# A change to a kernel

A Trainium2 kernel in raw Bass for eight cores. Each change is traced through the code before it is run; then its result is given, and at the end why.

## The inputs

From the reference program:

~~~python
D_MODEL = 1024
BATCH = 8
SEQ = 4096
DEPTH = 2
PLE_DIM = 256
N_MIXERS = 2
N_GLA_LAYERS = (DEPTH + 1) // 2
N_SWA_LAYERS = DEPTH // 2
GLA_HEADS = 4
GLA_DK = D_MODEL // 2 // GLA_HEADS
GLA_DV = D_MODEL // GLA_HEADS
GLA_LOWRANK = 16
GLA_TAU = 16.0
GLA_CHUNK = 64
GLA_IN_COLS = 2 * GLA_HEADS * GLA_DK + 2 * GLA_HEADS * GLA_DV + GLA_LOWRANK
SWA_HEAD_DIM = 64
SWA_Q_HEADS = D_MODEL // SWA_HEAD_DIM
SWA_KV_HEADS = 4
SWA_WINDOW = 128
SWA_BLOCK = 128
SWA_IN_COLS = (SWA_Q_HEADS + 2 * SWA_KV_HEADS) * SWA_HEAD_DIM
D_FF = 4 * D_MODEL
DEEPNORM_ALPHA = (2.0 * DEPTH) ** 0.25
DEEPNORM_BETA = (8.0 * DEPTH) ** -0.25
LN_EPS = 1e-5
RMS_EPS = 1e-5
kernel_name = 'hybrid_gla_swa_sink_deepnorm'
def setup_inputs(seed: int = 0) -> dict:
    key = jax.random.key(seed)
    ks = jax.random.split(key, 22)
    nrm = jax.random.normal
    f32 = jnp.float32
    D = D_MODEL
    x = nrm(ks[0], (BATCH, SEQ, D), f32)
    p = nrm(ks[1], (DEPTH, BATCH, SEQ, PLE_DIM), f32)
    gla_w_in = nrm(ks[2], (N_GLA_LAYERS, D, GLA_IN_COLS), f32) * D ** -0.5
    gla_w_gk_up = nrm(ks[3], (N_GLA_LAYERS, GLA_LOWRANK, GLA_HEADS * GLA_DK), f32) * GLA_LOWRANK ** -0.5
    gla_b_gk = 0.1 * nrm(ks[4], (N_GLA_LAYERS, GLA_HEADS * GLA_DK), f32)
    gla_norm_g = 1.0 + 0.02 * nrm(ks[5], (N_GLA_LAYERS, GLA_DV), f32)
    gla_w_out = nrm(ks[6], (N_GLA_LAYERS, GLA_HEADS * GLA_DV, D), f32) * (GLA_HEADS * GLA_DV) ** -0.5 * DEEPNORM_BETA
    swa_w_qkv = nrm(ks[7], (N_SWA_LAYERS, D, SWA_IN_COLS), f32) * D ** -0.5
    swa_b_qkv = 0.02 * nrm(ks[8], (N_SWA_LAYERS, SWA_IN_COLS), f32)
    swa_sinks = 0.5 * nrm(ks[9], (N_SWA_LAYERS, SWA_Q_HEADS), f32)
    swa_w_out = nrm(ks[10], (N_SWA_LAYERS, SWA_Q_HEADS * SWA_HEAD_DIM, D), f32) * (SWA_Q_HEADS * SWA_HEAD_DIM) ** -0.5 * DEEPNORM_BETA
    swa_b_out = 0.02 * nrm(ks[11], (N_SWA_LAYERS, D), f32)
    mlp_w_up = nrm(ks[12], (DEPTH, D, D_FF), f32) * D ** -0.5
    mlp_w_down = nrm(ks[13], (DEPTH, D_FF, D), f32) * D_FF ** -0.5 * DEEPNORM_BETA
    ln1_g = 1.0 + 0.02 * nrm(ks[14], (DEPTH, D), f32)
    ln1_b = 0.02 * nrm(ks[15], (DEPTH, D), f32)
    ln2_g = 1.0 + 0.02 * nrm(ks[16], (DEPTH, D), f32)
    ln2_b = 0.02 * nrm(ks[17], (DEPTH, D), f32)
    ple_w_proj = nrm(ks[18], (DEPTH, PLE_DIM, D), f32) * PLE_DIM ** -0.5
    ple_w_gate = nrm(ks[19], (DEPTH, D, D), f32) * D ** -0.5
    ple_b_gate = 0.02 * nrm(ks[20], (DEPTH, D), f32)
    return {'x': x, 'p': p,
            'gla_w_in': gla_w_in, 'gla_w_gk_up': gla_w_gk_up, 'gla_b_gk': gla_b_gk,
            'gla_norm_g': gla_norm_g, 'gla_w_out': gla_w_out,
            'swa_w_qkv': swa_w_qkv, 'swa_b_qkv': swa_b_qkv, 'swa_sinks': swa_sinks,
            'swa_w_out': swa_w_out, 'swa_b_out': swa_b_out,
            'mlp_w_up': mlp_w_up, 'mlp_w_down': mlp_w_down,
            'ln1_g': ln1_g, 'ln1_b': ln1_b, 'ln2_g': ln2_g, 'ln2_b': ln2_b,
            'ple_w_proj': ple_w_proj, 'ple_w_gate': ple_w_gate, 'ple_b_gate': ple_b_gate}
~~~

## The kernel

This version passes the check below. Parts that the changes do not touch are left out, as marked.

~~~python
from contextlib import ExitStack
import numpy as np
import concourse.bass as bass
import concourse.mybir as mybir
from concourse.bass_utils import run_bass_kernel_spmd
F32 = mybir.dt.float32
BF16 = mybir.dt.bfloat16
AF = mybir.ActivationFunctionType
ALU = mybir.AluOpType
D = 1024
SEQ = 4096
NB = 8
G = 512
NT = G // 128
NG = SEQ // G
NJ = 2 * NG
UW = 4096
ALPHA = float((2.0 * 2) ** 0.25)
LN_EPS = 1e-5
RMS_EPS = 1e-5
GLA_TAU = 16.0
HALF_LN = -0.6931471805599453
QSCALE = float(128 ** -0.5)
SLOTS = 7
def _fm(W):
    K, M = W.shape
    kc, mc = K // 128, M // 128
    return np.ascontiguousarray(W.reshape(kc, 128, mc, 128).transpose(1, 2, 0, 3)).reshape(128, mc * kc * 128)
def _tm(W, width):
    K, M = W.shape
    kc, nh = K // 128, M // width
    return np.ascontiguousarray(W.reshape(kc, 128, nh, width).transpose(1, 2, 0, 3)).reshape(128, nh * kc * width)
def _hperm():
    cols = []
    for c in range(2):
        for j in range(4):
            for hd in (8 * c + j, 8 * c + 4 + j):
                cols.extend(range(hd * 64, hd * 64 + 64))
    return np.array(cols)
# ... lines 40 to 43 left out
UNITS = (L0_UNITS, L1_UNITS)
NU = L0_N + L1_N
SM_BGK, SM_BQ, SM_BK, SM_SNK, SM_ROW, SM_LNC = 0, 4, 12, 14, 22, 278
SM_W = SM_LNC + 64
# ... lines 48 to 51 left out
    hp = _hperm()
# ... lines 53 to 64 left out
    wpj = np.stack([_tm(f(inp["ple_w_proj"][l]), 512) for l in range(2)])
# ... lines 66 to 86 left out
def prep_core(x, p):
    T = x.shape[0]
    ng = T // G
    xt = np.ascontiguousarray(x.reshape(ng, G, 8, 128).transpose(0, 3, 2, 1)).reshape(ng, 128, 8 * G)
    pt = np.ascontiguousarray(p.reshape(2, ng, G, 2, 128).transpose(0, 1, 4, 3, 2)).reshape(2, ng, 128, 2 * G)
    return dict(x=np.ascontiguousarray(x), xt=xt, pt=pt)
def layer_of(j):
    return j // NG
def group_of(j):
    return j % NG
def on_act(kind, *key):
    if kind == "up":
        return key[1] % 4 != 3
    if kind == "tr":
        return key[2] % 2 == 1
    if kind == "nrm":
        return key[2] % 2 == 0
    if kind in ("v", "hp"):
        return key[1] % 2 == 0
    return key[1] % 2 == 1
HALVED = ("up", "tr", "nrm", "v", "hp", "hc", "ot")
def mlp_steps(j):
    out = [[("up", j, m)] for m in range(32)]
    for half in range(2):
        for uu in range(4):
            for t in range(NT):
                out.append([("dn", j, half, uu, t)])
    for t in range(1, NT):
        out[-NT + t].append(("rst", j, 2, t - 1))
    out[-2].append(("nrm", j, 2, 0))
    out[-1].append(("nrm", j, 2, 1))
    return out
def post_steps(j):
    out = [(("rst", j, 2, 3), 0), (("nrm", j, 2, 2), 0), (("nrm", j, 2, 3), 0)]
    for q in range(4):
        out.append((("tr", j, 2, q), 0.5 if q else 3.0))
        out.append((("res", j, 2, q), 0))
    late = []
    for t in range(NT):
        for half in range(2):
            out.append((("gt", j, t, half), 0.7 if t + half else 1.2))
            out += late
            late = [(("gb", j, t, half), 0)]
            if half and layer_of(j) == 0:
                late.append((("hc", j, t), 0))
            if half and layer_of(j) == 0 and t:
                out.append((("hp", j, t - 1), 0.3))
    out += late
    if j + 1 < NJ:
        out.append((("lp", j + 1), 0))
    if layer_of(j) == 0:
        out.append((("hp", j, NT - 1), 1.0))
    return out
def tail_steps(j, last_half):
    out = last_half
    out += [(("res", j, 1, 0), 0), (("nrm", j, 1, 3), 0), (("res", j, 1, 1), 0)]
    out += [(("tr", j, 1, q), 0.5 if q else 2.0) for q in range(4)]
    out += [(("res", j, 1, 2), 0), (("res", j, 1, 3), 0)]
    return out
def wo_steps(j, t):
    out = [(("wo", j, t, 0), 0.7), (("wo", j, t, 1), 0.7)]
    if t:
        out.insert(1, (("nrm", j, 1, t - 1), 0))
    out.append((("rst", j, 1, t), 0))
    return out
def pre0_steps(j):
# ... lines 153 to 160 left out
    out.append((("lh", j), 0))
    late = []
    for half in range(2):
        for t in range(NT):
            out += [(("ra", j, t, half), 0.6)] + late
            late = [(("rb", j, t, half), 0)]
    out += [(("kt", j, 0), 0), (("ab", j, 0), 1.0)] + late + [(("kh", j, 0), 1.0)]
    for t in range(NT):
        out += [(("c1", j, t), 1.2), (("c2", j, t), 0)]
        if t + 1 < NT:
            out += [(("kt", j, t + 1), 0), (("ab", j, t + 1), 1.2), (("kh", j, t + 1), 1.2)]
        else:
            out += [(("none",), 1.5)]
        out.append((("og", j, t), 0))
        if t:
            out += wo_steps(j, t - 1)
        out.append((("ot", j, t), 1.0 if t else 2.0))
    last = wo_steps(j, NT - 1)
    last[0] = (last[0][0], 1.5)
    return tail_steps(j, out + last)
def pre1_steps(j):
    out = [(("lh", j), 0)]
    out += [(("q1", j, cc), 0.6) for cc in range(8)]
    out += [(("k1", j, m), 0.6) for m in range(2)]
    out += [(("v1", j, t), 0.5) for t in range(NT)]
    out += [(("bo", j, t), 0) for t in range(NT)]
    nu = 2 * NT
    for u in range(nu + 1):
        if u < nu:
            out.append((("sc", j, u, 0), 0.9))
        if u >= 2:
            out.append((("vc", j, u - 2), 0))
        if u:
            out += [(("va", j, u - 1), 1.2), (("vb", j, u - 1), 0)]
        if u < nu:
            out.append((("sc", j, u, 1), 0.9))
        if u >= 4 and u % 2 == 0:
            if u == nu:
                out.append((("vc", j, nu - 1), 0))
            out += wo_steps(j, u // 2 - 2)
    out.append((("kv", j), 0))
    last = wo_steps(j, NT - 1)
    return tail_steps(j, out + last)
def woven(main, side, ahead):
    total = sum(gap for _, gap in side)
    rate = (len(main) - ahead) / total if total else 0
    out, at, due = [], 0, 0.0
    for step, gap in side:
# ... lines 209 to 216 left out
def pre_steps(j):
    return pre0_steps(j) if layer_of(j) == 0 else pre1_steps(j)
def whole_order():
    out = [("lx", 0), ("lx", 1)] + [s for s, _ in pre0_steps(0)]
    at = out.index(("v", 0, 2, 1))
    out.insert(at, ("lp", 0))
    casts = 0
    for j in range(NJ):
        side = []
        if j:
            side.append((("lx", j + 1), 0))
            side += post_steps(j - 1)
        if j + 1 < NJ:
            side += pre_steps(j + 1)
        else:
            side = side[1:]
        main = mlp_steps(j)
        if 2 <= j < 7:
            for at in (4, 16, 28, 40, 52):
                if casts < L1_N:
                    main[at].append(("bg", casts))
                    casts += 1
        out += woven(main, side, 3)
    assert casts == L1_N
    return out + [s for s, _ in post_steps(NJ - 1)]
def unit_of(step):
    kind, j = step[0], step[1] if len(step) > 1 else None
# ... lines 244 to 251 left out
    if kind in ("q", "k"):
# ... lines 253 to 259 left out
    if kind in ("k1", "v1"):
        return j, "kv0"
    return None
def block_id(unit):
    j, name = unit
    return UNITS[layer_of(j)][name.rstrip("0123456789")] + int(name.lstrip("abcdefghijklmnopqrstuvwxyz")) + (L0_N if layer_of(j) else 0)
def ring_plan(order):
    first, last = {}, {}
    for i, step in enumerate(order):
# ... lines 269 to 282 left out
    def __init__(self):
        self.value = {}
    def __call__(self, name, n):
        if n <= self.value.get(name, 0):
            return False
        self.value[name] = n
        return True
PE_SEMS = ["up", "dn", "tr", "gt", "pj", "hp", "gkl", "da", "v", "q", "k", "ra", "ab", "kh", "c1", "c2", "ot", "wo", "q1", "k1", "v1", "sc", "va"]
DVE_SEMS = ["ini", "up", "dn", "bst", "mv", "nmr", "nrm", "tr", "gt", "pj", "gb", "hc", "hp", "gkl", "db", "v", "q", "k", "rb", "ab", "sb", "sf", "og", "ot",
            "wo", "q1", "v1", "sc", "vd", "vc", "car"]
ACT_SEMS = ["ini", "relu", "up", "lnv", "rst", "nrm", "tr", "res", "gt", "hc", "hp", "da1", "da", "dx", "db", "v", "ra", "kt", "kh", "ssq", "lns", "c1", "ot", "k1", "sc", "vl", "vb"]
POOL_SEMS = ["ini", "rm", "res", "dc", "rb", "bo", "sc", "kv"]
def build_nc():
    order = whole_order()
    place, behind, first = ring_plan(order)
    first_at = {}
    for u, i in first.items():
# ... lines 300 to 316 left out
    def stores_before(u):
        return stored[u]
    number, count = {}, {}
    for step in order:
        names = [step]
        if step[0] in HALVED:
# ... lines 323 to 326 left out
    def N(kind, *key):
        return number.get((kind,) + key, 0)
    def evicted(kind, *key):
        if on_act(kind, *key):
            return "act_" + kind, N(kind + "A", *key)
        return "dve_" + kind, N(kind + "D", *key)
    dn_number = {}
    for step in order:
        if step[0] == "dn" and step[3] == 3:
            dn_number[step[1], step[2], step[4]] = len(dn_number) + 1
    def dn_count(j, half, t):
        return dn_number[j, half, t]
    lnr_uses = []
    for step in order:
# ... lines 341 to 346 left out
    x_d = nc.dram_tensor("x", [SEQ, D], F32, kind="ExternalInput").ap()
    xt_d = nc.dram_tensor("xt", [NG, 128, 8 * G], F32, kind="ExternalInput").ap()
    pt_d = nc.dram_tensor("pt", [2, NG, 128, 2 * G], F32, kind="ExternalInput").ap()
    ws_d = nc.dram_tensor("ws", [NU, 128, UW], F32, kind="ExternalInput").ap()
    wpj_d = nc.dram_tensor("wpj", [2, 128, 2048], F32, kind="ExternalInput").ap()
    lnr_d = nc.dram_tensor("lnr", [4, 128, 2 * D], F32, kind="ExternalInput").ap()
    bor_d = nc.dram_tensor("bor", [128, D], F32, kind="ExternalInput").ap()
    wgl_d = nc.dram_tensor("wgl", [128, 128], F32, kind="ExternalInput").ap()
    wgu_d = nc.dram_tensor("wgu", [16, 512], F32, kind="ExternalInput").ap()
    sm_d = nc.dram_tensor("small", [128, SM_W + 256], F32, kind="ExternalInput").ap()
    bgr_d = nc.dram_tensor("bgr", [128, 2 * D], F32, kind="ExternalInput").ap()
    y_d = nc.dram_tensor("y", [SEQ, D], F32, kind="ExternalOutput").ap()
    wsb_d = nc.dram_tensor("wsb", [NU, 128, UW], BF16).ap()
    h1_d = nc.dram_tensor("hmid", [SEQ, D], F32).ap()
    xt1_d = nc.dram_tensor("xtmid", [NG, 128, 8 * G], BF16).ap()
    bos_d = nc.dram_tensor("bos", [128, D], F32).ap()
    st = ExitStack()
    with st:
        def sb(name, shape, dt):
            return st.enter_context(nc.sbuf_tensor(name, shape, dt))
        h_tok = [sb(f"h{c}", [128, NT, D], F32) for c in range(2)]
        xT = [sb(f"xT{c}", [128, 8, G], BF16) for c in range(2)]
        NAR = 32
# ... lines 370 to 376 left out
        S_f = carry[:, 0:2048].bitcast(F32).rearrange("p (h e) -> p h e", h=4)
        S_b = carry[:, 2048:3072].rearrange("p (h e) -> p h e", h=4)
        kT = carry[:, 0:1280].rearrange("p (m t) -> p m t", m=2)
        v_sb = carry[:, 1280:3200].rearrange("p (t e) -> p t e", t=NT + 1)
        pT = sb("pT", [128, 2, G], BF16)
        wpj = sb("wpj_sb", [128, 2048], BF16)
# ... lines 383 to 391 left out
        mv = [sb(f"mv{c}", [128, NT, 2], F32) for c in range(2)]
        bst = [sb(f"bst{c}", [128, NT, 12], F32) for c in range(2)]
        lnv = [sb(f"lnv{c}", [128, NT], F32) for c in range(2)]
        rstd = [sb(f"rstd{c}", [128, NT], F32) for c in range(2)]
        nmr = [sb(f"nmr{c}", [128, NT], F32) for c in range(2)]
        ebl = sb("ebl", [128, 4, NT], F32)
        ssq = sb("ssq", [128, 4], F32)
        lns = sb("lns", [128, 4], F32)
        rinv = sb("rinv", [128, 4], F32)
        ps = [st.enter_context(nc.psum_tensor(f"ps{i}", [128, 512], F32)) for i in range(8)]
        psb = [p_[:].bitcast(BF16) for p_ in ps]
        S = {}
        for e, kinds in (("pe", PE_SEMS), ("dve", DVE_SEMS), ("act", ACT_SEMS), ("pool", POOL_SEMS)):
            for k in kinds:
                S[f"{e}_{k}"] = st.enter_context(nc.semaphore(f"{e}_{k}"))
# ... lines 407 to 409 left out
        for n in dma_names:
            S[n] = st.enter_context(nc.semaphore(n))
        A_Q, A_K, A_V, A_G, A_X, A_KH, A_KHT, A_A, A_OG, A_S, A_P = 0, 4, 8, 16, 24, 24, 26, 28, 30, 16, 8
        def blk(c, i, n=1):
            return ar[c][:, i * 512:(i + n) * 512]
        def xin(c, kc):
            return blk(c, A_X + kc)
        def gate(c, t):
            return blk(c, A_G + 2 * t, 2)
        def p_blk(c, u, kt, hl):
            return blk(c, A_P + (u % 4) * 4 + kt * 2 + hl)
        def heads(ap):
            return ap.rearrange("p (j i) -> p j i", j=4)
        def slot_of(step):
            return ring[place[unit_of(step)]]
        def load_of(step):
            return landed[unit_of(step)]
        def chain(j):
            return j % 2
        def ln_col(j, w):
            return SM_LNC + layer_of(j) * 32 + (w - 1) * 16
        def half_of(i):
            return slice(i * 512, (i + 1) * 512)
        def tile_of(t):
            return slice(t * 128, (t + 1) * 128)
        side = {}
        turn = 0
        for step in order:
            k = step[0]
            if k in ("tr", "hp", "gkl", "da", "v", "q", "k", "ra", "q1", "k1", "v1"):
                side[step] = 4 + turn % 4
                turn += 1
            elif k == "gt":
                turn += turn % 2
                side[step] = 4 + turn % 4
                turn += 2
            elif k in ("ab", "ot"):
                side[step] = 6
            elif k == "kh":
                side[step] = 7
            elif k in ("c1", "sc"):
                side[step] = 4
# ... lines 452 to 455 left out
        def bank_of(step):
            if step[0] == "up":
                return step[2] % 4
            if step[0] == "dn":
                return step[4]
            return side[step]
        def input_ready(j):
            return ("lx" if layer_of(j) == 0 else "lm") + str(chain(j)), 16 * (group_of(j) // 2 + 1)
        def hid_ready(j, m):
            return (("act_up", N("upA", j, m)), ("dve_up", N("upD", j, m)))
        def rows_ready(j, t):
            return f"lh{chain(j)}{t}", 16 * (j // 2 + 1)
        def normed(j, w):
            return N("trA", j, w, 3), N("trD", j, w, 2)
        last_gt = lambda j: N("gt", j, NT - 1, 1)
        with nc.Block() as block:
            @block.tensor
            def _(pe):
                due = Reached()
                empty = {b: ("dve_ini", 0) for b in range(8)}
                for step in order:
# ... lines 477 to 529 left out
                    elif kind == "gt":
# ... lines 531 to 538 left out
                        if due("dve_tr", d):
                            pe.wait_ge(S["dve_tr"], d)
                        for kc in range(8):
                            ins = pe.matmul(ps[b][:], lhsT=xT[c][:, kc, tile_of(t)], rhs=wt[:, half_of(kc)], start=(kc == 0), stop=(kc == 7))
                        ins.then_inc(S["pe_gt"], 1)
                        empty[b] = ("dve_gt", N(*step))
                        name, n = empty[b + 1]
                        if due(name, n):
                            pe.wait_ge(S[name], n)
                        if due("wpj", 16 * (layer_of(j) + 1)):
                            pe.wait_ge(S["wpj"], 16 * (layer_of(j) + 1))
                        if due("pT", 16 * N("lp", j)):
                            pe.wait_ge(S["pT"], 16 * N("lp", j))
                        for k2 in range(2):
                            ins = pe.matmul(ps[b + 1][:], lhsT=pT[:, k2, tile_of(t)], rhs=wpj[:, half_of(half * 2 + k2)], start=(k2 == 0), stop=(k2 == 1))
                        ins.then_inc(S["pe_pj"], 1)
                        empty[b + 1] = ("dve_pj", N("gb", j, t, half))
                    elif kind == "hp":
                        _, j, t = step
                        b = bank_of(step)
                        name, n = empty[b]
                        if due(name, n):
                            pe.wait_ge(S[name], n)
# ... lines 562 to 637 left out
                    elif kind == "kh":
# ... lines 639 to 645 left out
                        if due("act_kt", N("kt", j, t)):
                            pe.wait_ge(S["act_kt"], N("kt", j, t))
                        for hd in range(4):
                            ins = pe.transpose(psb[b][:, tile_of(hd)], blk(c, A_KHT + t % 2)[:, tile_of(hd)], identb[:])
                        ins.then_inc(S["pe_kh"], 1)
                        empty[b] = ("act_kh", N(*step))
                    elif kind == "c1":
                        _, j, t = step
                        c, b0 = chain(j), bank_of(step)
                        if due("dve_ab", N("ab", j, t)):
                            pe.wait_ge(S["dve_ab"], N("ab", j, t))
                        name, n = evicted("v", j, t, 1)
                        if due(name, n):
                            pe.wait_ge(S[name], n)
                        if due("dve_ini", 2):
                            pe.wait_ge(S["dve_ini"], 2)
                        if due("dve_sb", N(*step) - 1):
                            pe.wait_ge(S["dve_sb"], N(*step) - 1)
                        for half in range(2):
                            b = b0 + half
                            name, n = empty[b]
                            if due(name, n):
                                pe.wait_ge(S[name], n)
                            for q_ in range(2):
# ... lines 670 to 675 left out
                    elif kind == "c2":
                        _, j, t = step
                        c, b0 = chain(j), bank_of(step)
                        if due("act_kh", N("kh", j, t)):
                            pe.wait_ge(S["act_kh"], N("kh", j, t))
                        for half in range(2):
                            b = b0 + half
# ... lines 683 to 794 left out
            def _(dve):
# ... lines 796 to 803 left out
                dve.tensor_scalar(out=nbgk[:], in0=small[:, SM_BGK:SM_BGK + 4], scalar1=-1.0, scalar2=None, op0=ALU.mult).then_inc(S["dve_ini"], 1)
                xnb_free = {t: ("pe_tr", 0) for t in range(NT)}
                halves = 0
                for step in order:
# ... lines 808 to 832 left out
                    elif kind == "nrm":
# ... lines 834 to 838 left out
                        if not on_act(*step):
                            name, n = xnb_free[t]
                            if due(name, n):
                                dve.wait_ge(S[name], n)
                            dve.tensor_scalar(out=xnb[:, t, :], in0=h_tok[c][:, t, :], scalar1=mv[c][:, t, 0:1], scalar2=rstd[c][:, t:t + 1], op0=ALU.subtract, op1=ALU.mult).then_inc(S["dve_nrm"], 1)
                        xnb_free[t] = ("pe_tr", N("tr", j, w, 3))
                    elif kind == "tr" and not on_act(*step):
# ... lines 846 to 855 left out
                    elif kind == "gt":
# ... lines 857 to 859 left out
                        if due("bgb", 16 * (layer_of(j) + 1)):
                            dve.wait_ge(S["bgb"], 16 * (layer_of(j) + 1))
                        if due("pe_gt", N(*step)):
                            dve.wait_ge(S["pe_gt"], N(*step))
                        if t >= 2 and due("dve_gb", N("gb", j, t - 2, half)):
                            dve.wait_ge(S["dve_gb"], N("gb", j, t - 2, half))
                        dve.tensor_tensor(out=sg[:], in0=ps[b][:], in1=bgb[:, half_of(half)], op=ALU.add).then_inc(S["dve_gt"], 1)
                    elif kind == "gb":
                        _, j, t, half = step
                        c, b = chain(j), bank_of(("gt", j, t, half)) + 1
                        sg = fbuf[(t * 2 + half) % 4]
                        hs = h_tok[c][:, t, half_of(half)]
                        if due("act_gt", N("gt", j, t, half)):
                            dve.wait_ge(S["act_gt"], N("gt", j, t, half))
                        if due("pe_pj", N("gt", j, t, half)):
                            dve.wait_ge(S["pe_pj"], N("gt", j, t, half))
                        dve.scalar_tensor_tensor(out=sg[:], in0=sg[:], scalar=1.0, in1=ps[b][:], op0=ALU.add, op1=ALU.mult).then_inc(S["dve_pj"], 1)
                        if due("pool_res", N("res", j, 2, t)):
                            dve.wait_ge(S["pool_res"], N("res", j, 2, t))
                        if due("dve_pj", N(*step)):
                            dve.wait_ge(S["dve_pj"], N(*step))
                        dve.scalar_tensor_tensor(out=hs, in0=sg[:], scalar=0.5, in1=hs, op0=ALU.mult, op1=ALU.add).then_inc(S["dve_gb"], 1)
                    elif kind == "hc":
                        _, j, t = step
                        if not on_act(*step):
                            if due("dve_gb", N("gb", j, t, 1)):
                                dve.wait_ge(S["dve_gb"], N("gb", j, t, 1))
                            name, n = xnb_free[t]
                            if due(name, n):
# ... lines 889 to 891 left out
                    elif kind == "hp" and not on_act(*step):
                        _, j, t = step
                        b = bank_of(step)
                        if due("pe_hp", N(*step)):
                            dve.wait_ge(S["pe_hp"], N(*step))
                        dve.tensor_copy(out=xT[chain(j)][:, :, tile_of(t)], in_=psb[b].rearrange("p (k i) -> p k i", k=8)).then_inc(S["dve_hp"], 1)
                    elif kind == "gkl":
                        _, j = step
# ... lines 900 to 902 left out
                    elif kind == "db":
                        _, j, hd = step
                        X, E = fbuf[(hd % 2) * 2], fbuf[(hd % 2) * 2 + 1]
# ... lines 906 to 915 left out
                    elif kind == "q":
# ... lines 917 to 919 left out
                        if due("pe_q", N(*step)):
                            dve.wait_ge(S["pe_q"], N(*step))
                        dve.scalar_tensor_tensor(out=blk(chain(j), A_Q + hd), in0=ps[bank_of(step)][:], scalar=QSCALE, in1=fbuf[(hd % 2) * 2 + 1][:], op0=ALU.mult, op1=ALU.mult).then_inc(S["dve_q"], 1)
                    elif kind == "k":
                        _, j, hd = step
                        if due("pe_k", N(*step)):
                            dve.wait_ge(S["pe_k"], N(*step))
                        dve.tensor_tensor(out=blk(chain(j), A_K + hd), in0=ps[bank_of(step)][:], in1=fbuf[(hd % 2) * 2][:], op=ALU.mult).then_inc(S["dve_k"], 1)
                    elif kind == "rb":
                        _, j, t, half = step
                        sg = fbuf[(half * NT + t) % 4]
                        if due("act_ra", N("ra", j, t, half)):
                            dve.wait_ge(S["act_ra"], N("ra", j, t, half))
                        dve.scalar_tensor_tensor(out=sg[:], in0=sg[:], scalar=1.0, in1=ps[bank_of(("ra", j, t, half))][:], op0=ALU.add, op1=ALU.mult).then_inc(S["dve_rb"], 1)
                    elif kind == "ab":
                        _, j, t = step
                        if due("pool_ini", 2):
                            dve.wait_ge(S["pool_ini"], 2)
                        if due("pe_ab", N(*step)):
                            dve.wait_ge(S["pe_ab"], N(*step))
                        dve.tensor_tensor(out=heads(blk(chain(j), A_A + t % 2)), in0=heads(ps[bank_of(step)][:]), in1=mask2[:, 1:2, :].broadcast_to([128, 4, 128]), op=ALU.mult).then_inc(S["dve_ab"], 1)
                    elif kind == "c2":
                        _, j, t = step
# ... lines 943 to 945 left out
                        if due("pool_dc", N("dc", j, 3)):
                            dve.wait_ge(S["pool_dc"], N("dc", j, 3))
                        if due("dve_ini", 2):
                            dve.wait_ge(S["dve_ini"], 2)
                        if due("dve_sf", 2 * N(*step) - 2):
                            dve.wait_ge(S["dve_sf"], 2 * N(*step) - 2)
                        for hd in range(4):
                            ins = dve.scalar_tensor_tensor(out=S_b[:, hd, :], in0=S_f[:, hd, :], scalar=ebl[:, hd, t:t + 1], in1=ps[b0 + hd // 2][:, (hd % 2) * 256:(hd % 2) * 256 + 256], op0=ALU.mult, op1=ALU.add)
                        ins.then_inc(S["dve_sb"], 1)
                        if due("dve_sb", N(*step)):
                            dve.wait_ge(S["dve_sb"], N(*step))
                        for hd in range(4):
                            ins = dve.scalar_tensor_tensor(out=S_f[:, hd, :], in0=S_f[:, hd, :], scalar=ebl[:, hd, t:t + 1], in1=ps[b0 + hd // 2][:, (hd % 2) * 256:(hd % 2) * 256 + 256], op0=ALU.mult, op1=ALU.add)
                            if hd % 2 == 1:
                                ins.then_inc(S["dve_sf"], 1)
                    elif kind == "og":
                        _, j, t = step
                        c = chain(j)
                        b0 = bank_of(("c1", j, t))
                        if due("act_c1", N("c1", j, t)):
                            dve.wait_ge(S["act_c1"], N("c1", j, t))
                        if due("pool_rb", N("rb", j, t, 1)):
                            dve.wait_ge(S["pool_rb"], N("rb", j, t, 1))
                        if due("pe_ot", N("ot", j, t) - 1):
                            dve.wait_ge(S["pe_ot"], N("ot", j, t) - 1)
                        for hd in range(4):
                            cs = slice((hd % 2) * 256, (hd % 2) * 256 + 256)
# ... lines 973 to 975 left out
                    elif kind == "ot" and not on_act(*step):
# ... lines 977 to 980 left out
                        if due("pe_ot", N(*step)):
                            dve.wait_ge(S["pe_ot"], N(*step))
                        dve.tensor_copy(out=xT[c][:, :, tile_of(t)], in_=psb[bank_of(step)].rearrange("p (k i) -> p k i", k=8)).then_inc(S["dve_ot"], 1)
                    elif kind == "wo":
                        _, j, t, half = step
# ... lines 986 to 992 left out
                        if due("pool_bo", N("bo", j, t)):
                            dve.wait_ge(S["pool_bo"], N("bo", j, t))
                        dve.scalar_tensor_tensor(out=hs, in0=hs, scalar=ALPHA, in1=ps[b][:], op0=ALU.mult, op1=ALU.add).then_inc(S["dve_wo"], 1)
                        if due("dve_wo", N(*step)):
                            dve.wait_ge(S["dve_wo"], N(*step))
                        dve.bn_stats(out=bst[c][:, t, half * 6:(half + 1) * 6], in_=hs).then_inc(S["dve_bst"], 1)
                        halves += 1
                        if half == 1:
                            if due("dve_bst", halves):
                                dve.wait_ge(S["dve_bst"], halves)
                            dve.bn_aggr(out=mv[c][:, t, :], in_=bst[c][:, t, :]).then_inc(S["dve_mv"], 1)
                    elif kind == "q1":
                        _, j, cc = step
                        if due("pe_q1", N(*step)):
                            dve.wait_ge(S["pe_q1"], N(*step))
                        dve.tensor_scalar(out=blk(chain(j), cc), in0=ps[bank_of(step)][:], scalar1=small[:, SM_BQ + cc:SM_BQ + cc + 1], scalar2=0.125, op0=ALU.add, op1=ALU.mult).then_inc(S["dve_q1"], 1)
                    elif kind == "k1" and step == ("k1", NG, 0):
                        if due("dve_sf", 2 * N("c2", NG - 1, NT - 1)):
                            dve.wait_ge(S["dve_sf"], 2 * N("c2", NG - 1, NT - 1))
                        if due("pe_c2", N("c2", NG - 1, NT - 1)):
                            dve.wait_ge(S["pe_c2"], N("c2", NG - 1, NT - 1))
                        dve.memset(v_sb, 1.0).then_inc(S["dve_car"], 1)
                        dve.wait_ge(S["dve_car"], 1)
                        for i in (0, 2, 3, 5):
                            dve.memset(v_sb[:, 0, i * 64:(i + 1) * 64], 0.0)
                        dve.memset(kT[:, :, 0:128], 0.0).then_inc(S["dve_car"], 1)
                    elif kind == "v1":
# ... lines 1020 to 1028 left out
                        dve.tensor_tensor(out=v_sb[:, t + 1, :].rearrange("p (c a e) -> p c a e", c=2, a=3)[:, :, 0:3:2, :], in0=ps[bank_of(step)][:, 0:256].rearrange("p (c a e) -> p c a e", c=2, a=2),
                                          in1=small[:, SM_ROW:SM_ROW + 256].rearrange("p (c a e) -> p c a e", c=2, a=2), op=ALU.add).then_inc(S["dve_v1"], 1)
                    elif kind == "sc":
                        _, j, u, kt = step
# ... lines 1033 to 1035 left out
                        if due("act_sc", 2 * N(*step) - 1):
                            dve.wait_ge(S["act_sc"], 2 * N(*step) - 1)
                        dve.tensor_tensor(out=heads(pb), in0=heads(pb), in1=mask2[:, kt:kt + 1, :].broadcast_to([128, 4, 128]), op=ALU.mult).then_inc(S["dve_sc"], 1)
                    elif kind == "va":
                        _, j, u = step
# ... lines 1041 to 1059 left out
            def _(act):
# ... lines 1061 to 1066 left out
                for step in order:
# ... lines 1068 to 1152 left out
                    elif kind == "da":
                        _, j, hd = step
                        X = fbuf[(hd % 2) * 2]
# ... lines 1156 to 1171 left out
                    elif kind == "dc":
                        _, j, hd = step
                        X, E = fbuf[(hd % 2) * 2], fbuf[(hd % 2) * 2 + 1]
# ... lines 1175 to 1198 left out
                    elif kind == "kt":
# ... lines 1200 to 1207 left out
                        if due("pe_kh", N("kh", j, t) - 2):
                            act.wait_ge(S["pe_kh"], N("kh", j, t) - 2)
                        for hd in range(4):
                            ins = act.activation(out=blk(c, A_KHT + t % 2)[:, tile_of(hd)], in_=blk(c, A_K + hd)[:, tile_of(t)], func=AF.Copy, scale=ebl[:, hd, t:t + 1])
                        ins.then_inc(S["act_kt"], 1)
                    elif kind == "kh":
                        _, j, t = step
                        if due("pe_c2", N("c2", j, t) - 2):
                            act.wait_ge(S["pe_c2"], N("c2", j, t) - 2)
                        if due("pe_kh", N(*step)):
                            act.wait_ge(S["pe_kh"], N(*step))
                        act.copy(out=blk(chain(j), A_KH + t % 2), in_=psb[bank_of(step)][:, 0:512]).then_inc(S["act_kh"], 1)
                    elif kind == "c1":
                        _, j, t = step
# ... lines 1222 to 1224 left out
                        if due("dve_og", N("og", j, t) - 1):
                            act.wait_ge(S["dve_og"], N("og", j, t) - 1)
                        if due("pool_rb", N("rb", j, NT - 1, 1)):
                            act.wait_ge(S["pool_rb"], N("rb", j, NT - 1, 1))
                        for hd in range(4):
                            ins = act.activation(out=fbuf[hd][:, 0:256], in_=ps[b0 + hd // 2][:, (hd % 2) * 256:(hd % 2) * 256 + 256], func=AF.Square, accum_out=ssq[:, hd:hd + 1])
                        ins.then_inc(S["act_ssq"], 1)
                        if due("act_ssq", N(*step)):
                            act.wait_ge(S["act_ssq"], N(*step))
                        act.activation(out=lns[:], in_=ssq[:], func=AF.Ln, bias=RMS_EPS, scale=1.0 / 256.0).then_inc(S["act_lns"], 1)
                        if due("act_lns", N(*step)):
                            act.wait_ge(S["act_lns"], N(*step))
                        act.activation(out=rinv[:], in_=lns[:], func=AF.Exp, scale=-0.5, bias=HALF_LN).then_inc(S["act_c1"], 1)
                    elif kind == "ot" and on_act(*step):
                        _, j, t = step
                        c = chain(j)
                        if due("sx" + str(c), 16 * (j // 2)):
                            act.wait_ge(S["sx" + str(c)], 16 * (j // 2))
                        if due("pe_ot", N(*step)):
                            act.wait_ge(S["pe_ot"], N(*step))
                        act.copy(out=xT[c][:, :, tile_of(t)], in_=psb[bank_of(step)].rearrange("p (k i) -> p k i", k=8)).then_inc(S["act_ot"], 1)
                    elif kind == "k1":
                        _, j, m = step
# ... lines 1248 to 1254 left out
                    elif kind == "sc":
                        _, j, u, kt = step
                        c, b0 = chain(j), bank_of(step)
                        if u >= 4:
                            if due("pe_va", N("va", j, u - 4)):
                                act.wait_ge(S["pe_va"], N("va", j, u - 4))
                        if due("pe_sc", N(*step)):
                            act.wait_ge(S["pe_sc"], N(*step))
                        for hl in range(2):
                            act.activation(out=p_blk(c, u, kt, hl), in_=ps[b0 + hl][:], func=AF.Exp).then_inc(S["act_sc"], 1)
                    elif kind == "vb":
                        _, j, u = step
# ... lines 1267 to 1274 left out
            def _(pool):
                due = Reached()
                def cast_blocks(units):
                    for u in units:
                        slot = place[u]
                        if u in fresh:
                            pool.dma_start(out=ring[slot][:], in_=ws_d[block_id(u)]).then_inc(S[f"cast{slot}"], 16)
                def rows_next(turn):
                    if turn < len(lnr_uses):
                        if lnr_uses[turn][0] == "bo":
                            pool.dma_start(out=lnr[:, 0, :], in_=bos_d[:, :]).then_inc(S["lnr"], 16)
                        else:
                            _, j, w = lnr_uses[turn]
                            pool.dma_start(out=lnr[:].rearrange("p a d -> p (a d)"), in_=lnr_d[layer_of(j) * 2 + w - 1]).then_inc(S["lnr"], 16)
# ... lines 1289 to 1300 left out
                for i, step in enumerate(order):
                    kind = step[0]
                    if kind == "lx" and 2 <= step[1] < NG:
                        _, j = step
                        c = chain(j)
                        if due("pe_dn", N("dn", j - 2, 1, 3, NT - 1)):
                            pool.wait_ge(S["pe_dn"], N("dn", j - 2, 1, 3, NT - 1))
                        pool.dma_start(out=blk(c, A_X, 8), in_=xt_d[group_of(j)]).then_inc(S[f"lx{c}"], 16)
                    elif kind == "bg":
# ... lines 1310 to 1317 left out
                                pool.wait_ge(S[f"bg{k % 4}"], 16 * (k // 4))
                        pool.dma_start(out=wsb_d[L0_N + k], in_=ws_d[L0_N + k]).then_inc(S[f"bg{k % 4}"], 16)
                    elif kind == "lp":
                        _, j = step
                        layer = layer_of(j)
                        if j:
                            if due("pe_pj", N("gt", j - 1, NT - 1, 1)):
                                pool.wait_ge(S["pe_pj"], N("gt", j - 1, NT - 1, 1))
                            if due("dve_gt", N("gt", j - 1, NT - 1, 1)):
                                pool.wait_ge(S["dve_gt"], N("gt", j - 1, NT - 1, 1))
                        pool.dma_start(out=pT[:].rearrange("p k t -> p (k t)"), in_=pt_d[layer, group_of(j)]).then_inc(S["pT"], 16)
                        if j in (0, NG):
                            pool.dma_start(out=wpj[:], in_=wpj_d[layer]).then_inc(S["wpj"], 16)
                            pool.dma_start(out=bgb[:], in_=bgr_d[:, layer * D:(layer + 1) * D]).then_inc(S["bgb"], 16)
                    elif kind == "dc":
                        _, j, hd = step
                        if due("act_db", N(*step)):
                            pool.wait_ge(S["act_db"], N(*step))
                        pool.tensor_copy(out=ebl[:, hd, :], in_=fbuf[(hd % 2) * 2 + 1][:].rearrange("p (t i) -> p t i", t=NT)[:, :, 127]).then_inc(S["pool_dc"], 1)
                    elif kind == "rb":
                        _, j, t, half = step
# ... lines 1339 to 1343 left out
                        pool.tensor_tensor(out=blk(chain(j), A_G + 2 * t + half).rearrange("p (a e) -> p a e", a=2), in0=sg[:].rearrange("p (a e) -> p a e", a=2),
                                           in1=small[:, SM_ROW:SM_ROW + 256].unsqueeze(1).broadcast_to([128, 2, 256]), op=ALU.mult).then_inc(S["pool_rb"], 1)
                    elif kind == "res":
                        _, j, w, t = step
                        c, turn = chain(j), lnr_turn[("res", j, w)]
                        if due("lnr", 16 * (turn + 1)):
                            pool.wait_ge(S["lnr"], 16 * (turn + 1))
                        if due("act_res", N(*step)):
                            pool.wait_ge(S["act_res"], N(*step))
                        pool.tensor_tensor(out=h_tok[c][:, t, :], in0=h_tok[c][:, t, :], in1=lnr[:, 0, :], op=ALU.mult).then_inc(S["pool_rm"], 1)
                        if due("pool_rm", N(*step)):
                            pool.wait_ge(S["pool_rm"], N(*step))
# ... lines 1356 to 1469 left out
def kernel(**inputs):
    shared = prep_shared(inputs)
    x = np.asarray(inputs["x"], np.float32)
    p = np.asarray(inputs["p"], np.float32)
    nc = build_nc()
    in_maps = []
    for c in range(NB):
        m = dict(shared)
        m.update(prep_core(x[c], p[:, c]))
        in_maps.append(m)
    res = run_bass_kernel_spmd(nc, in_maps, core_ids=list(range(NB)))
    return np.stack([r["y"] for r in res.results], axis=0).astype(np.float32)
~~~

## The check

Each version is built for the chip and then run in the instruction-level simulator with its race detector on. The run must end, and the outputs must be finite and agree with the reference within bounds. A version can fail by a data race, a semaphore race, a deadlock, NaN or inf, wrong values, a read of memory that it has not written, or a refusal by the build. The simulator fills memory that was never written with NaN and refuses most reads of bytes that still belong to an earlier tile.

## Change 1, to the kernel above

~~~diff
--- before.py
+++ after.py
@@ -119,28 +119,27 @@
 def post_steps(j):
     out = [(("rst", j, 2, 3), 0), (("nrm", j, 2, 2), 0), (("nrm", j, 2, 3), 0)]
     for q in range(4):
-        out.append((("tr", j, 2, q), 0.5 if q else 3.0))
+        out.append((("tr", j, 2, q), 0.5 if q else 4.0))
         out.append((("res", j, 2, q), 0))
-    late = []
-    for t in range(NT):
-        for half in range(2):
-            out.append((("gt", j, t, half), 0.7 if t + half else 1.2))
-            out += late
-            late = [(("gb", j, t, half), 0)]
-            if half and layer_of(j) == 0:
-                late.append((("hc", j, t), 0))
-            if half and layer_of(j) == 0 and t:
-                out.append((("hp", j, t - 1), 0.3))
-    out += late
+    hand = layer_of(j) == 0
+    for i in range(2 * NT):
+        out.append((("gt", j, i // 2, i % 2), 0.8 if i else 2.0))
+        if i:
+            out.append((("gb", j, (i - 1) // 2, (i - 1) % 2), 0))
+        if hand and i and i % 2 == 0:
+            out.append((("hc", j, i // 2 - 1), 0))
+        if hand and i > 3 and i % 2 == 0:
+            out.append((("hp", j, i // 2 - 2), 0.2))
+    out.append((("gb", j, NT - 1, 1), 1.0))
     if j + 1 < NJ:
         out.append((("lp", j + 1), 0))
-    if layer_of(j) == 0:
-        out.append((("hp", j, NT - 1), 1.0))
+    if hand:
+        out += [(("hc", j, NT - 1), 0), (("hp", j, NT - 2), 0.3), (("hp", j, NT - 1), 2.0)]
     return out
 def tail_steps(j, last_half):
     out = last_half
     out += [(("res", j, 1, 0), 0), (("nrm", j, 1, 3), 0), (("res", j, 1, 1), 0)]
-    out += [(("tr", j, 1, q), 0.5 if q else 2.0) for q in range(4)]
+    out += [(("tr", j, 1, q), 0.5 if q else 3.0) for q in range(4)]
     out += [(("res", j, 1, 2), 0), (("res", j, 1, 3), 0)]
     return out
 def wo_steps(j, t):
@@ -164,36 +163,36 @@
         for t in range(NT):
             out += [(("ra", j, t, half), 0.6)] + late
             late = [(("rb", j, t, half), 0)]
-    out += [(("kt", j, 0), 0), (("ab", j, 0), 1.0)] + late + [(("kh", j, 0), 1.0)]
+    out += late + [(("kt", j, 0), 0), (("ab", j, 0), 0.8), (("kh", j, 0), 0.8), (("kt", j, 1), 0), (("ab", j, 1), 0.6), (("kh", j, 1), 0.8)]
     for t in range(NT):
-        out += [(("c1", j, t), 1.2), (("c2", j, t), 0)]
-        if t + 1 < NT:
-            out += [(("kt", j, t + 1), 0), (("ab", j, t + 1), 1.2), (("kh", j, t + 1), 1.2)]
+        out += [(("c1", j, t), 1.0), (("c2", j, t), 0), (("sb", j, t), 0)]
+        if t:
+            proj = wo_steps(j, t - 1)
+            out += [(proj[0][0], 1.0)] + proj[1:-2] + [(("og", j, t), 0), (proj[-2][0], 0.3), proj[-1]]
         else:
-            out += [(("none",), 1.5)]
-        out.append((("og", j, t), 0))
-        if t:
-            out += wo_steps(j, t - 1)
-        out.append((("ot", j, t), 1.0 if t else 2.0))
+            out += [(("og", j, t), 0)]
+        if t + 2 < NT:
+            out += [(("kt", j, t + 2), 0), (("ab", j, t + 2), 1.0), (("kh", j, t + 2), 0.4)]
+        out.append((("ot", j, t), 1.2 if t else 2.2))
     last = wo_steps(j, NT - 1)
     last[0] = (last[0][0], 1.5)
     return tail_steps(j, out + last)
 def pre1_steps(j):
     out = [(("lh", j), 0)]
-    out += [(("q1", j, cc), 0.6) for cc in range(8)]
-    out += [(("k1", j, m), 0.6) for m in range(2)]
-    out += [(("v1", j, t), 0.5) for t in range(NT)]
+    out += [(("q1", j, cc), 1.0) for cc in range(8)]
+    out += [(("k1", j, m), 1.0) for m in range(2)]
+    out += [(("v1", j, t), 0.8) for t in range(NT)]
     out += [(("bo", j, t), 0) for t in range(NT)]
     nu = 2 * NT
     for u in range(nu + 1):
         if u < nu:
-            out.append((("sc", j, u, 0), 0.9))
+            out.append((("sc", j, u, 0), 1.0))
         if u >= 2:
             out.append((("vc", j, u - 2), 0))
         if u:
-            out += [(("va", j, u - 1), 1.2), (("vb", j, u - 1), 0)]
+            out += [(("va", j, u - 1), 1.0), (("vb", j, u - 1), 0)]
         if u < nu:
-            out.append((("sc", j, u, 1), 0.9))
+            out.append((("sc", j, u, 1), 1.0))
         if u >= 4 and u % 2 == 0:
             if u == nu:
                 out.append((("vc", j, nu - 1), 0))
@@ -288,9 +287,9 @@
         self.value[name] = n
         return True
 PE_SEMS = ["up", "dn", "tr", "gt", "pj", "hp", "gkl", "da", "v", "q", "k", "ra", "ab", "kh", "c1", "c2", "ot", "wo", "q1", "k1", "v1", "sc", "va"]
-DVE_SEMS = ["ini", "up", "dn", "bst", "mv", "nmr", "nrm", "tr", "gt", "pj", "gb", "hc", "hp", "gkl", "db", "v", "q", "k", "rb", "ab", "sb", "sf", "og", "ot",
+DVE_SEMS = ["ini", "up", "dn", "bst", "mv", "nmr", "nrm", "tr", "gt", "pj", "gb", "hc", "hp", "gkl", "db", "v", "q", "k", "rb", "ab", "sf", "og", "ot",
             "wo", "q1", "v1", "sc", "vd", "vc", "car"]
-ACT_SEMS = ["ini", "relu", "up", "lnv", "rst", "nrm", "tr", "res", "gt", "hc", "hp", "da1", "da", "dx", "db", "v", "ra", "kt", "kh", "ssq", "lns", "c1", "ot", "k1", "sc", "vl", "vb"]
+ACT_SEMS = ["ini", "relu", "up", "lnv", "rst", "nrm", "tr", "res", "gt", "hc", "hp", "da1", "da", "dx", "db", "v", "ra", "kt", "kh", "ssq", "lns", "c1", "sb", "ot", "k1", "sc", "vl", "vb"]
 POOL_SEMS = ["ini", "rm", "res", "dc", "rb", "bo", "sc", "kv"]
 def build_nc():
     order = whole_order()
@@ -436,13 +435,9 @@
         turn = 0
         for step in order:
             k = step[0]
-            if k in ("tr", "hp", "gkl", "da", "v", "q", "k", "ra", "q1", "k1", "v1"):
+            if k in ("tr", "hp", "gt", "gb", "gkl", "da", "v", "q", "k", "ra", "q1", "k1", "v1"):
                 side[step] = 4 + turn % 4
                 turn += 1
-            elif k == "gt":
-                turn += turn % 2
-                side[step] = 4 + turn % 4
-                turn += 2
             elif k in ("ab", "ot"):
                 side[step] = 6
             elif k == "kh":
@@ -542,7 +537,10 @@
                             ins = pe.matmul(ps[b][:], lhsT=xT[c][:, kc, tile_of(t)], rhs=wt[:, half_of(kc)], start=(kc == 0), stop=(kc == 7))
                         ins.then_inc(S["pe_gt"], 1)
                         empty[b] = ("dve_gt", N(*step))
-                        name, n = empty[b + 1]
+                    elif kind == "gb":
+                        _, j, t, half = step
+                        b = bank_of(step)
+                        name, n = empty[b]
                         if due(name, n):
                             pe.wait_ge(S[name], n)
                         if due("wpj", 16 * (layer_of(j) + 1)):
@@ -550,9 +548,9 @@
                         if due("pT", 16 * N("lp", j)):
                             pe.wait_ge(S["pT"], 16 * N("lp", j))
                         for k2 in range(2):
-                            ins = pe.matmul(ps[b + 1][:], lhsT=pT[:, k2, tile_of(t)], rhs=wpj[:, half_of(half * 2 + k2)], start=(k2 == 0), stop=(k2 == 1))
+                            ins = pe.matmul(ps[b][:], lhsT=pT[:, k2, tile_of(t)], rhs=wpj[:, half_of(half * 2 + k2)], start=(k2 == 0), stop=(k2 == 1))
                         ins.then_inc(S["pe_pj"], 1)
-                        empty[b + 1] = ("dve_pj", N("gb", j, t, half))
+                        empty[b] = ("dve_pj", N(*step))
                     elif kind == "hp":
                         _, j, t = step
                         b = bank_of(step)
@@ -659,8 +657,8 @@
                             pe.wait_ge(S[name], n)
                         if due("dve_ini", 2):
                             pe.wait_ge(S["dve_ini"], 2)
-                        if due("dve_sb", N(*step) - 1):
-                            pe.wait_ge(S["dve_sb"], N(*step) - 1)
+                        if due("act_sb", N(*step) - 1):
+                            pe.wait_ge(S["act_sb"], N(*step) - 1)
                         for half in range(2):
                             b = b0 + half
                             name, n = empty[b]
@@ -866,13 +864,13 @@
                         dve.tensor_tensor(out=sg[:], in0=ps[b][:], in1=bgb[:, half_of(half)], op=ALU.add).then_inc(S["dve_gt"], 1)
                     elif kind == "gb":
                         _, j, t, half = step
-                        c, b = chain(j), bank_of(("gt", j, t, half)) + 1
+                        c, b = chain(j), bank_of(step)
                         sg = fbuf[(t * 2 + half) % 4]
                         hs = h_tok[c][:, t, half_of(half)]
                         if due("act_gt", N("gt", j, t, half)):
                             dve.wait_ge(S["act_gt"], N("gt", j, t, half))
-                        if due("pe_pj", N("gt", j, t, half)):
-                            dve.wait_ge(S["pe_pj"], N("gt", j, t, half))
+                        if due("pe_pj", N(*step)):
+                            dve.wait_ge(S["pe_pj"], N(*step))
                         dve.scalar_tensor_tensor(out=sg[:], in0=sg[:], scalar=1.0, in1=ps[b][:], op0=ALU.add, op1=ALU.mult).then_inc(S["dve_pj"], 1)
                         if due("pool_res", N("res", j, 2, t)):
                             dve.wait_ge(S["pool_res"], N("res", j, 2, t))
@@ -949,11 +947,8 @@
                             dve.wait_ge(S["dve_ini"], 2)
                         if due("dve_sf", 2 * N(*step) - 2):
                             dve.wait_ge(S["dve_sf"], 2 * N(*step) - 2)
-                        for hd in range(4):
-                            ins = dve.scalar_tensor_tensor(out=S_b[:, hd, :], in0=S_f[:, hd, :], scalar=ebl[:, hd, t:t + 1], in1=ps[b0 + hd // 2][:, (hd % 2) * 256:(hd % 2) * 256 + 256], op0=ALU.mult, op1=ALU.add)
-                        ins.then_inc(S["dve_sb"], 1)
-                        if due("dve_sb", N(*step)):
-                            dve.wait_ge(S["dve_sb"], N(*step))
+                        if due("act_sb", N(*step) - 1):
+                            dve.wait_ge(S["act_sb"], N(*step) - 1)
                         for hd in range(4):
                             ins = dve.scalar_tensor_tensor(out=S_f[:, hd, :], in0=S_f[:, hd, :], scalar=ebl[:, hd, t:t + 1], in1=ps[b0 + hd // 2][:, (hd % 2) * 256:(hd % 2) * 256 + 256], op0=ALU.mult, op1=ALU.add)
                             if hd % 2 == 1:
@@ -1007,8 +1002,8 @@
                             dve.wait_ge(S["pe_q1"], N(*step))
                         dve.tensor_scalar(out=blk(chain(j), cc), in0=ps[bank_of(step)][:], scalar1=small[:, SM_BQ + cc:SM_BQ + cc + 1], scalar2=0.125, op0=ALU.add, op1=ALU.mult).then_inc(S["dve_q1"], 1)
                     elif kind == "k1" and step == ("k1", NG, 0):
-                        if due("dve_sf", 2 * N("c2", NG - 1, NT - 1)):
-                            dve.wait_ge(S["dve_sf"], 2 * N("c2", NG - 1, NT - 1))
+                        if due("act_sb", N("sb", NG - 1, NT - 1)):
+                            dve.wait_ge(S["act_sb"], N("sb", NG - 1, NT - 1))
                         if due("pe_c2", N("c2", NG - 1, NT - 1)):
                             dve.wait_ge(S["pe_c2"], N("c2", NG - 1, NT - 1))
                         dve.memset(v_sb, 1.0).then_inc(S["dve_car"], 1)
@@ -1235,6 +1230,12 @@
                         if due("act_lns", N(*step)):
                             act.wait_ge(S["act_lns"], N(*step))
                         act.activation(out=rinv[:], in_=lns[:], func=AF.Exp, scale=-0.5, bias=HALF_LN).then_inc(S["act_c1"], 1)
+                    elif kind == "sb":
+                        if due("dve_ini", 2):
+                            act.wait_ge(S["dve_ini"], 2)
+                        if due("dve_sf", 2 * N(*step)):
+                            act.wait_ge(S["dve_sf"], 2 * N(*step))
+                        act.copy(out=S_b, in_=S_f).then_inc(S["act_sb"], 1)
                     elif kind == "ot" and on_act(*step):
                         _, j, t = step
                         c = chain(j)
@@ -1321,8 +1322,8 @@
                         _, j = step
                         layer = layer_of(j)
                         if j:
-                            if due("pe_pj", N("gt", j - 1, NT - 1, 1)):
-                                pool.wait_ge(S["pe_pj"], N("gt", j - 1, NT - 1, 1))
+                            if due("pe_pj", N("gb", j - 1, NT - 1, 1)):
+                                pool.wait_ge(S["pe_pj"], N("gb", j - 1, NT - 1, 1))
                             if due("dve_gt", N("gt", j - 1, NT - 1, 1)):
                                 pool.wait_ge(S["dve_gt"], N("gt", j - 1, NT - 1, 1))
                         pool.dma_start(out=pT[:].rearrange("p k t -> p (k t)"), in_=pt_d[layer, group_of(j)]).then_inc(S["pT"], 16)
~~~

### Trace

1. The hunks, in diff order.
   - `post_steps`: a new gap for `tr`; one loop over i=0..7 emits `gt` i, `gb` i-1, `hc` and `hp`; `lp` follows.
   - `tail_steps`: a gap only.
   - `pre0_steps`: the last `rb` moves ahead of `kt`/`ab`; `kt`, `ab`, `kh` run two tiles ahead; a new step `sb`; `wo` half 0 moves ahead of `og`.
   - `pre1_steps`: gaps only.
   - Semaphores: `dve_sb` goes, `act_sb` comes.
   - `side`: `gt` and `gb` each take one rotating bank of 4..7.
   - PE: the `wpj` matmul moves from `gt` to `gb`; `c1` waits `act_sb`.
   - DVE: `gb` uses its own bank; `c2` no longer writes `S_b`; the `k1` memset waits `act_sb`.
   - ACT: `sb` copies `S_f` to `S_b`.
   - Pool: `lp` counts by `gb`.

2. Order of the new post loop.
   - The order is gt0, gt1, gb0, gt2, gb1, hc0, gt3, gb2, gt4, gb3, hc1, hp0, gt5, gb4, gt6, gb5, hc2, hp1, gt7, gb6, gb7, lp, hc3, hp2, hp3.
   - All eight `gt`, eight `gb`, four `hc` and four `hp` appear once. hc t comes after gb 2t+1, which matches `dve_gb` N("gb", j, t, 1).
   - hp t follows hc t and both gates of tile t. Its eviction into `xT` tile t waits on `pe_hp`, and the Trainium skill's tensor engine page says matmuls complete in program order, so the `gt` reads are finished by then.

3. Does `fbuf` collide, as `gb` lags `gt`?
   - gt i writes `fbuf[i % 4]`. For t>=2 it waits `dve_gb` of i-4.
   - gt4 comes after gb0 in DVE order (gb2 is already issued), and gt7 waits for gb3, issued earlier. Each wait points backwards, so there is neither overwrite nor cycle.

4. Banks of `gt` and `gb`.
   - From turn 0, gt0 takes 4, gt1 5, gb0 6, gt2 7, gb1 4. PE gb1 reads `empty[4] = ("dve_gt", N(gt0))`, and DVE performs gt0 first.
   - `empty[b] = ("dve_pj", N(*step))` names the DVE instruction that reads the bank.
   - DVE reads `bank_of(step)`, the same entry of `side`, so writer and reader agree.
   - The old even alignment served `b + 1`, and the shown code no longer uses that for `gt`. Closed.

5. `pe_pj` counting.
   - It was incremented once per `gt` and is now incremented once per `gb`, in the same sequence, so N(gb) equals N(gt) for the same key.
   - `lp` for j+1 waits for gb7 of j, the last reader of `pT` and `wpj`, and for `dve_gt` of gt7, the last reader of `bgb`. It is placed after gb7. gb of j needs `pT` at 16·N("lp", j), issued during post j-1. No cycle.

6. `S_f` and `S_b`, first trip.
   - DVE initialises both, and ACT waits `dve_ini` 2. `c1` number 1 waits for 0.
   - DVE `c2` #1 waits `act_sb` 0, updates `S_f`, and raises `dve_sf` to 2 after head 3. ACT `sb` #1 waits 2 and copies float32 to bf16 in SBUF, both [128,4,256], legal for ScalarE.
   - `c1` #2 waits `act_sb` 1. The values match the old direct write to bf16: the same fp32 result, then rounded.

7. Can `sb` overwrite `S_b` while `c1` reads it?
   - `sb` n waits `dve_sf` 2n. DVE `c2` consumes the PSUM of PE `c2` n, whose wait sits in left-out lines 943 to 945, not touched by the diff. PE issues `c2` after `c1` and completes in order.
   - Does DVE overwrite `S_f` under the copy? `c2` n+1 waits `act_sb` n.
   - Middle trip n=17: DVE waits `act_sb` 16 and `dve_sf` 32, ACT waits 34. The last, n=32, waits 64. Both directions are ordered.

8. The alias in `carry`.
   - `v_sb` covers columns 1280 to 3200, over both `S_f` (0 to 2048) and `S_b` (2048 to 3072).
   - The memset waits `act_sb` 32, which itself follows `dve_sf` 64, and `pe_c2` of the last tile, which follows the last `c1`. The removed `dve_sf` wait is thus still implied.

9. Two-ahead buffers. Per group PE now runs ab0, kh0, ab1, kh1, c1 0, c2 0, ab2, kh2, ot0, c1 1, c2 1, wo(0,0), wo(0,1), ab3, kh3, ot1, c1 2, and so on.
   - `A_A + t % 2`: DVE `ab` 2 rewrites block 28, which c1 0 read. Its only PE wait is `pe_ab` of ab2, and ab2 is behind c1 0 on PE. The same holds for ab3 and c1 1.
   - `A_KHT`: kt2 waits `pe_kh` N-2, that is kh0. `A_KH`: kh2 waits `pe_c2` N-2, that is c2 0. Both lie earlier.
   - Blocks 24 to 31 overlap x. ab and kh follow every `ra` on PE. kt1 follows kt0 on in-order ACT; part of the `kt` waits is left out (1200 to 1207), but kt0 still stands after every `ra`.

10. Cycles across engines.
   - ab1 needs bank 6 freed by `dve_ab` ab0. kh1 needs bank 7 freed by `act_kh` kh0, and its `kt` 1. Both precede.
   - ACT runs kt0, kh0, kt1, kh1, c1 0, sb0, kt2, kh2. sb0 waits for DVE c2 0, which waits for PE c2 0, which needs only kh0 and the freed banks. kh1's eviction comes before c1 0 on ACT, so a bank 7 use by c2 0 would also be met.
   - DVE runs c2 0, og0, ab2, ot0. PE ot0 needs bank 6, freed by `dve_ab` ab2, already issued. `og` t waits `pe_ot` of t-1, placed earlier.

11. `wo` half 0 now precedes `og` t, while `c1` t still fills banks 4 and 5.
   - Would PE wait on `dve_og` t while DVE sits at wo(t-1, 0)? Only if half 0 used bank 4 or 5. The bank of `wo` is in left-out lines 452 to 455, so it cannot be settled from the print and no fault is charged to it.
   - Data for it: `ot` t-1 is evicted before c1 t on either engine. The slice `proj[1:-2]` is empty for t=1 and holds the `nrm` for t=2, 3. `proj[-2]` is half 1 and `proj[-1]` the `rst`, so nothing is lost or duplicated.

12. `rb` before `ab`.
   - The last `ra` bank is freed by `rb`, which DVE now performs before ab0. That only advances the release.
   - The `c1` scratch in `fbuf` still waits `pool_rb` of the last half and `dve_og` of the previous tile, so `ssq` and `rinv` stay guarded too.

13. The order feeds `ring_plan` and `woven`, partly left out. The new `sb` is an ordinary step and takes its number from the loop over `order`; a plan rebuilt from the order has no shown constant to contradict.

14. Weighing. No shown access is left unordered, and each shown wait points to an earlier step. The riskiest new access is the ACT copy of `S_f` into `S_b`; `act.wait_ge(S["dve_sf"], 2 * N(*step))` and the DVE wait on `act_sb` N-1 close it. The remaining doubt is the unprinted bank of `wo`, which could turn step 11 into a deadlock. The forecast is a pass.

Verdict before the run: it passes the check (chance of passing: 72 in 100).

### Result

The version passed the check. It also gave the right result on a Trainium2 chip.

## Why change 1 passed

A near version deadlocked:

~~~text
DeadlockException: Deadlock detected!
simulate(): machine quiescent with 5 timeline(s) still parked — deadlock:
  Core 0: DVE waits for PE, PE waits for DVE.
  Core 0: DVE is stuck at I-19105 (EventSemaphore, just before kernel.py:938): pe_ab (Sem112) is 8 and must be >= 9. PE I-2338 (Matmult, kernel.py:633) would add 1, but comes 4 instructions after I-2334, where PE is stuck; 23 more instructions would add to it.
  Core 0: PE is stuck at I-2334 (EventSemaphore, just before kernel.py:633): dve_rb (Sem141) is 23 and must be >= 24. DVE I-19108 (TensorScalarPtr, kernel.py:931) would add 1, but comes 3 instructions after I-19105, where DVE is stuck; 40 more instructions would add to it.
[cut]
~~~

From that version to this one:

~~~diff
--- before.py
+++ after.py
@@ -164,5 +164,5 @@
             out += [(("ra", j, t, half), 0.6)] + late
             late = [(("rb", j, t, half), 0)]
-    out += [(("kt", j, 0), 0), (("ab", j, 0), 0.6)] + late + [(("kh", j, 0), 0.8), (("kt", j, 1), 0), (("ab", j, 1), 0.6), (("kh", j, 1), 0.8)]
+    out += late + [(("kt", j, 0), 0), (("ab", j, 0), 0.8), (("kh", j, 0), 0.8), (("kt", j, 1), 0), (("ab", j, 1), 0.6), (("kh", j, 1), 0.8)]
     for t in range(NT):
         out += [(("c1", j, t), 1.0), (("c2", j, t), 0), (("sb", j, t), 0)]
~~~

The easiest place to break was the release of bank 6. `elif k in ("ab", "ot")` fixes `ab` there, while `ra` rotates through banks 4 to 7 by `4 + turn % 4`. A rotating `ra` bank is freed by `dve_rb`, and DVE and PE each follow the one `order`.

The near version placed `ab` 0 ahead of `late`, the last `rb`. Its message shows the cycle. DVE waits at `ab` for `pe_ab` 9, the first `ab` of the third group (4 per group). PE, before that `ab` matmul, waits for `dve_rb` 24, the last `rb` of that group (8 per group), which stands 3 instructions behind the stuck DVE wait. Likely that group's last `ra` had drawn bank 6. Groups one and two got through the same order, which fits a bank that rotates.

This version's `out += late + [(("kt", j, 0), 0), (("ab", j, 0), 0.8), ...` puts the last `rb` first on DVE, so the release precedes the wait whichever bank is drawn. The deciding rule comes from code and message: a bank's release must stand earlier on its engine than any wait needing the bank's next writer.

The starting kernel also had `ab` before `late`. Likely its rotation, with `turn += turn % 2` at each `gt`, kept the last `ra` off bank 6; this change removes that alignment. The exact turns rest on left-out lines.

The trace in hindsight. Step 12 touches the deciding line but does not see its weight. "That only advances the release" is true, yet it leaves out that the earlier release is what removes a cycle: with `ab` first the near version deadlocks at `pe_ab` 9 against `dve_rb` 24. Step 10 begins with "ab1 needs bank 6" and does not ask who held bank 6 before `ab` 0. Step 4 closes the lost even alignment without following it to the last `ra` bank, so the pass was right with its main risk only partly closed.

Step 7 (the DVE wait for `pe_c2`), part of step 9 (`kt` waits), step 11 (bank of `wo`) and step 13 rested on left-out lines. The pass settles step 11's open doubt: no deadlock arose there in the run.

To carry over. When a change alters how PSUM banks rotate, or moves a step with a fixed bank, check who last held that bank and that the release stands earlier on its engine than the wait for the new writer.
